# A change to a kernel

A Trainium2 kernel in Tile for eight cores. Each change is traced through the code before it is run; then its result is given, and at the end why.

## The inputs

From the reference program:

~~~python
D_MODEL = 1024
BATCH = 1
SEQ = 512
DEPTH = 1
GRID_W = 64
CTX_LEN = 256
HEAD_DIM = 64
NA_WIDTH = D_MODEL // 2
NA_HEADS = NA_WIDTH // HEAD_DIM
NA_ROWS = 8
NA_COLS = 16
CONV_CH = D_MODEL // 4
CONV_K = 3
FOURIER_WIDTH = D_MODEL - NA_WIDTH - CONV_CH
FOURIER_GROUPS = 4
FOURIER_GROUP_DIM = FOURIER_WIDTH // FOURIER_GROUPS
IN_WIDTH = 3 * NA_WIDTH + 3 * CONV_CH + FOURIER_WIDTH
N_EXPERTS = 16
CAPACITY_FACTOR = 2
EXPERT_HIDDEN = 256 * (-(-8 * D_MODEL // (3 * 256)))
N_MOD = 6
RMS_EPS = 1e-6
NEG_INF = -1e30
kernel_name = 'hybrid_na_conv_fourier_ec_block'
_drawn_inputs = setup_float32
def setup_float32(seed: int = 0) -> dict:
    key = jax.random.key(0)
    ks = jax.random.split(key, 20)
    d = D_MODEL
    nrm = lambda k, shape, s: jax.random.normal(k, shape, jnp.float32) * s
    return {
        'x': nrm(ks[0], (BATCH, SEQ, d), 1.0),
        'c': nrm(ks[1], (BATCH, d), 1.0),
        'ctx': nrm(ks[2], (BATCH, CTX_LEN, d), 1.0),
        'c_ctx': nrm(ks[3], (d,), 1.0),
        'w_mod': nrm(ks[4], (DEPTH, d, N_MOD * d), 0.5 * d ** -0.5),
        'b_mod': nrm(ks[5], (DEPTH, N_MOD * d), 0.02),
        'g_pre_mix': 1.0 + nrm(ks[6], (DEPTH, d), 0.05),
        'g_post_mix': 1.0 + nrm(ks[7], (DEPTH, d), 0.05),
        'g_pre_ffn': 1.0 + nrm(ks[8], (DEPTH, d), 0.05),
        'g_post_ffn': 1.0 + nrm(ks[9], (DEPTH, d), 0.05),
        'w_in': nrm(ks[10], (DEPTH, d, IN_WIDTH), d ** -0.5),
        'rpb': nrm(ks[11], (DEPTH, NA_HEADS, 2 * NA_ROWS - 1, 2 * NA_COLS - 1), 0.1),
        'conv_w': nrm(ks[12], (DEPTH, CONV_K, CONV_CH), CONV_K ** -0.5),
        'g_mix_out': 1.0 + nrm(ks[13], (DEPTH, d), 0.05),
        'w_out': nrm(ks[14], (DEPTH, d, d), d ** -0.5),
        'w_router': nrm(ks[15], (DEPTH, d, N_EXPERTS), d ** -0.5),
        'w_gate': nrm(ks[16], (DEPTH, N_EXPERTS, d, EXPERT_HIDDEN), d ** -0.5),
        'w_up': nrm(ks[17], (DEPTH, N_EXPERTS, d, EXPERT_HIDDEN), d ** -0.5),
        'w_down': nrm(ks[18], (DEPTH, N_EXPERTS, EXPERT_HIDDEN, d), EXPERT_HIDDEN ** -0.5),
    }
def setup_float32(seed=0):
    import zlib
    import numpy as np
    out = dict(_drawn_inputs(seed))
    spreads = {}
    factors = {'g_post_ffn': 3.803, 'rpb': 2.994}
    for name, (base, spread) in spreads.items():
        noise = np.random.default_rng([zlib.crc32(name.encode()), seed]).standard_normal(out[name].shape)
        drawn = base * np.exp(spread * noise) if base else spread * noise
        out[name] = jnp.asarray(drawn.astype(out[name].dtype))
    for name, factor in factors.items():
        out[name] = (out[name] * factor).astype(out[name].dtype)
    return out
def setup_inputs():
    return {k: jnp.asarray(v).astype(jnp.bfloat16) for k, v in setup_float32(0).items()}
~~~

## The kernel

This version passes the check below. Parts that the changes do not touch are left out, as marked.

~~~python
import numpy as np
import concourse.bass as bass
from concourse import mybir
BF = mybir.dt.bfloat16
F32 = mybir.dt.float32
ALU = mybir.AluOpType
ACTF = mybir.ActivationFunctionType
AX = mybir.AxisListType
EPS = 1e-6
TINY = 1e-37
def input_shard_spec():
    a = ("core_a", "core_b", "hbm")
    return {
        "w_mod": (None, None, a),
        "w_gate": (None, a, None, None),
        "w_up": (None, a, None, None),
        "w_down": (None, a, None, None),
        "rpb": (None, a, None, None),
        "conv_w": (None, None, a),
    }
def _constants():
    p = np.arange(128)
# ... lines 23 to 32 left out
    cl = p // 8
# ... lines 34 to 36 left out
    for v, c0 in enumerate((0, 16, 48)):
# ... lines 38 to 44 left out
    for rk in range(8):
        ohr[rk - r + 7, rk, p] = 1.0
    return cf, dft, mask.reshape(128, 768), ohr.reshape(15, 1024)
def kernel(tc, ins, outs):
    import ml_dtypes
    nc = tc.nc
    V, A, T, G, SP = nc.vector, nc.scalar, nc.tensor, nc.gpsimd, nc.sync
# ... lines 52 to 56 left out
    pid = nc.partition_id()
    groups = [list(range(8))]
    def bc(ap, shape):
        return ap.to_broadcast(shape)
    from contextlib import ExitStack
    es = ExitStack()
    with es:
        ARENA = 54 * 1024
        NS = 37
        RING = es.enter_context(tc.sbuf_pool(name="ring", bufs=1))
        AR = es.enter_context(tc.sbuf_pool(name="arena", bufs=1))
        PS = es.enter_context(tc.psum_pool(name="ps", bufs=1))
        placed = {False: [], True: []}
        def al(name, shape, dt, a, b, top=False):
            size = int(np.prod(shape[1:])) * (4 if dt == F32 else 2)
            size = -(-size // 32) * 32
            off = 0
            for o, s in sorted((o, s) for o, s, pa, pb in placed[top] if not (pb < a or b < pa)):
                if o - off >= size:
                    break
                off = max(off, o + s)
            assert off + size <= (NS * 4096 if top else ARENA), (name, off + size)
            placed[top].append((off, size, a, b))
            if top:
                return RING.tile(list(shape), dt, name=name, tag=name, offset=NS * 4096 - off - size)
            return AR.tile(list(shape), dt, name=name, tag=name, offset=off)
        def ps(shape=(128, 512), dt=F32, acc=False):
            return PS.tile(list(shape), dt, name="ps", tag="acc" if acc else "ps", bufs=1 if acc else 7)
        END = 99
        bar = tc.no_sync_barrier
        def warm(n, src):
            p_ = ps()
            for _ in range(n):
                T.matmul(p_[:], idb[:], src, start=True, stop=True)
            bar()
        idf = al("idf", [128, 128], F32, 0, END)
        idb = al("idb", [128, 128], BF, 0, END)
        ones = al("ones", [128, 128], F32, 0, END)
        gmat = al("gmat", [128, 128], F32, 0, 6)
        epsc = al("epsc", [128, 1], F32, 0, END)
        dmy = al("dmy", [128, 1], F32, 0, END)
        io64 = al("io64", [64, 64], F32, 0, END)
        vec = al("vec", [128, 104], F32, 0, 6)
        vecc = al("vecc", [128, 16], F32, 0, 6)
        modall = al("modall", [128, 8, 12], F32, 0, 6)
        YR = al("YR", [128, 8, 64], F32, 0, 5.2)
# ... lines 103 to 106 left out
        x1 = al("x1", [128, 8, 64], F32, 0, END)
        GA = al("GA", [128, 8], F32, 0, 6)
        two = al("two", [128, 1], F32, 0, 6)
        wrf = al("wrf", [128, 8, 16], F32, 0, 6)
        vst0 = al("vst0", [16, 128], BF, 0, 0, top=True)
        vstA = al("vstA", [56, 128], BF, 0, 0, top=True)
        vstB = al("vstB", [35, 128], BF, 0, 3)
        wmod = al("wmod", [128, 8, 768], BF, 0, 0, top=True)
        rpbs = al("rpbs", [15, 31], BF, 0, 0, top=True)
        ohrs = al("ohrs", [15, 8, 128], BF, 0, 0, top=True)
        onh = al("onh", [128, 16], F32, 0, 0)
        msk = al("msk", [128, 3, 256], BF, 0, 2, top=True)
        xr = al("xr", [128, 6, 1024], BF, 0, 2, top=True)
        w = al("w", [128, 8, 352], BF, 0, 2, top=True)
        cfs = al("cfs", [128, 1024], F32, 0, 4)
# ... lines 122 to 125 left out
        wmv = ins["w_mod"][0].rearrange("(t p) f -> p t f", p=128)
        G.memset(idf[:], 0.0)
        G.affine_select(out=idf[:], in_=idf[:], compare_op=ALU.not_equal, fill=1.0, base=0, pattern=[[-1, 128]], channel_multiplier=1)
        bar()
        SP.dma_start(out=vst0[0:8, :], in_=rows(ins["c"][0]))
        A.dma_start(out=vst0[8:16, :], in_=rows(ins["c_ctx"]))
        A.dma_start(out=wmod[:], in_=wmv)
        SP.dma_start(out=rpbs[:], in_=ins["rpb"][0, 0])
        SP.dma_start(out=ohrs[:], in_=ohr_d[:, :].rearrange("d (k p) -> d k p", k=8))
        SP.dma_start(out=xr[:, 0:4, :], in_=ins["x"][0].rearrange("(i p) d -> p i d", p=128))
        SP.dma_start(out=vstA[0:48, :], in_=rows(ins["b_mod"][0]))
        SP.dma_start(out=vstA[48:56, :], in_=rows(ins["g_pre_mix"][0]))
        win = ins["w_in"][0].rearrange("(t p) f -> p t f", p=128)
        for g in range(3):
            SP.dma_start(out=w[:, :, 64 * g:64 * g + 64], in_=win[:, :, bass.ds(pid * 64 + 512 * g, 64)])
        SP.dma_start(out=w[:, :, 192:256], in_=win[:, :, bass.ds((pid // 2) * 64 + 2304, 64)])
        for g in range(3):
            SP.dma_start(out=w[:, :, 256 + 32 * g:288 + 32 * g], in_=win[:, :, bass.ds(pid * 32 + 1536 + 256 * g, 32)])
        SP.dma_start(out=xr[:, 4:6, :], in_=ins["ctx"][0].rearrange("(i p) d -> p i d", p=128))
        for i, nm in enumerate(("g_post_mix", "g_pre_ffn", "g_post_ffn")):
            G.dma_start(out=vstB[8 * i:8 * i + 8, :], in_=rows(ins[nm][0]))
        gm = ins["g_mix_out"][0]
        G.dma_start(out=vstB[24:32, 0:64], in_=gm[0:512].rearrange("(r p) -> r p", p=64))
        G.dma_start(out=vstB[24:32, 64:96], in_=gm[512:768].rearrange("(r p) -> r p", p=32))
        G.dma_start(out=vstB[24:32, 96:128], in_=gm[768:1024].rearrange("(r p) -> r p", p=32))
        G.dma_start(out=vstB[32:35, 0:32], in_=ins["conv_w"][0])
        SP.dma_start(out=msk[:], in_=mask_d[:, :].rearrange("p (v f) -> p v f", v=3))
        SP.dma_start(out=dfts[:], in_=dft_d[bass.ds(pid % 2, 1), :, :].rearrange("a p f -> (a p) f"))
        SP.dma_start(out=wrb[:], in_=ins["w_router"][0].rearrange("(t p) e -> p t e", p=128))
        cfd = SP.dma_start(out=cfs[:], in_=cf_d[:, :])
        stream = [cfd]
        def wdma(out, in_):
            d = SP.dma_start(out=out, in_=in_)
            if len(stream) >= 3:
                tc.add_manual_dep(
                    d.ins, stream[-3].ins.name,
                    mybir.DependencyInfo(mybir.DependencyClass.Sync, mybir.DependencyReason.DATA),
                    reason="bounded depth of the weight stream",
                )
            stream.append(d)
        nslot = [0]
        def slot(shape, n=1):
            i = nslot[0]
            nslot[0] += n
            return RING.tile(shape, BF, name=f"wt{i}", tag=f"wt{i}", offset=(i % NS) * 4096)
        wov = ins["w_out"][0]
        wo = slot([128, 8, 1024], 4)
        SP.dma_start(out=wo[0:64], in_=wov[0:512].rearrange("(r p) d -> p r d", p=64))
        wdma(wo[64:96], wov[512:768].rearrange("(r p) d -> p r d", p=32))
        wdma(wo[96:128], wov[768:1024].rearrange("(r p) d -> p r d", p=32))
        NC = 11
        gt, ut, dt_, db = {}, {}, {}, {}
        jobs = []
        def load(store, key, shape, part, view):
            def job():
                t = slot(shape)
                wdma(t[:] if part is None else t[:, :part, :], view)
                store[key] = t
            jobs.append(job)
        def pump(upto):
            while jobs and nslot[0] < upto:
                jobs.pop(0)()
        def stream_expert(e):
            gv = ins["w_gate"][0, e].rearrange("(t p) f -> p t f", p=128)
            uv = ins["w_up"][0, e].rearrange("(t p) f -> p t f", p=128)
            dv = ins["w_down"][0, e].rearrange("(t p) d -> p t d", p=128)
            for ci in range(NC):
                j = 256 * ci
                for store, view in ((gt, gv), (ut, uv)):
                    load(store, (e, ci), [128, 8, 256], None, view[:, :, j:j + 256])
                if e == 0:
                    load(dt_, ci, [128, 2, 1024], None, dv[:, 2 * ci:2 * ci + 2, :])
            if e == 1:
                for cb in range(4):
                    for f0 in range(0, 22, 8):
                        f1 = min(22, f0 + 8)
                        load(db, (cb, f0 // 8), [128, 8, 256], f1 - f0, dv[:, f0:f1, cb * 256:cb * 256 + 256])
        stream_expert(0)
        stream_expert(1)
        pump(NS - 15)
        V.memset(epsc[:], EPS)
        A.activation(dmy[:], epsc[:], ACTF.Exp)
        V.tensor_copy(idb[:], idf[:])
        V.memset(ones[:], 1.0 / 1024)
        V.memset(two[:], 2.0 / 1024)
        V.memset(gmat[:], 0.0)
        V.memset(gmat[0:64, 0:64], 1.0 / 512)
        V.memset(gmat[64:96, 64:96], 1.0 / 256)
        V.memset(gmat[96:128, 96:128], 1.0 / 256)
        G.memset(onh[:], 1.0)
        G.affine_select(out=onh[:], in_=onh[:], compare_op=ALU.is_ge, fill=0.0, base=0, pattern=[[-8, 16]], channel_multiplier=1)
        G.affine_select(out=onh[:], in_=onh[:], compare_op=ALU.is_ge, fill=0.0, base=7, pattern=[[8, 16]], channel_multiplier=-1)
        G.iota(io64[:], pattern=[[1, 64]], base=0, channel_multiplier=0, allow_small_or_imprecise_dtypes=True)
        natrow = al("natrow", [128, 512], F32, 0, 5.3)
        natc = al("natc", [128, 8], F32, 0, 5.3)
        G.iota(natrow[:].rearrange("p (c r) -> p c r", r=8), pattern=[[1, 64], [64, 8]], base=0, channel_multiplier=0, allow_small_or_imprecise_dtypes=True)
        G.iota(natc[:], pattern=[[8, 8]], base=0, channel_multiplier=0, allow_small_or_imprecise_dtypes=True)
        eT = al("eT", [128, 8, 48], BF, 0, 0, top=True)
        V.memset(eT[:], 0.0)
        bar()
        pvt = ps((128, 16), BF)
        T.transpose(pvt[:], vst0[:], idb[0:16, 0:16])
        V.tensor_copy(vecc[:], pvt[:])
        ex = al("ex", [128, 16], F32, 0, 0)
        A.activation(ex[:], vecc[:], ACTF.Exp, scale=-1.0)
        V.tensor_scalar(ex[:], ex[:], 1.0, None, ALU.add)
        V.reciprocal(ex[:], ex[:])
        sil = al("sil", [128, 16], F32, 0, 0)
        V.tensor_tensor(sil[:], vecc[:], ex[:], ALU.mult)
        s4 = al("s4", [128, 8, 4], BF, 0, 0)
        sv = sil[:].rearrange("p (c t) -> p t c", c=2)
        V.tensor_copy(s4[:, :, 0:2], sv)
        V.tensor_tensor(s4[:, :, 2:4], sv, s4[:, :, 0:2], ALU.subtract)
        bar()
        pe_ = ps((128, 8, 31))
        for rk in range(8):
            T.matmul(pe_[:, rk, :], ohrs[:, rk, :], rpbs[:], start=True, stop=True)
        V.tensor_copy(eT[:, :, 8:39], pe_[:])
        bacc_ = al("bacc", [128, 32, 8], BF, 0, 2, top=True)
        def shift(cl):
            s = 15 - cl
            src = eT[:, :, s:s + 32].rearrange("p r j -> p j r")
            if cl == 0:
                V.tensor_scalar(bacc_[:], src, onh[:, 0:1], None, ALU.mult)
            else:
                V.scalar_tensor_tensor(bacc_[:], src, onh[:, cl:cl + 1], bacc_[:], ALU.mult, ALU.add)
        for cl in range(8):
            shift(cl)
        bar()
        pm = ps((128, 6, 4))
        for b in range(6):
            for k in range(8):
                T.matmul(pm[:, b, :], wmod[:, k, b * 128:(b + 1) * 128], s4[:, k, :], start=(k == 0), stop=(k == 7))
        pms = al("pms", [128, 6, 4], F32, 0, 0)
        V.tensor_copy(pms[:], pm[:])
        modl = al("modl", [128, 6, 2], F32, 0, 1)
        V.tensor_tensor(modl[:], pms[:, :, 0:2], pms[:, :, 2:4], ALU.add)
        bar()
        Y = al("Y", [128, 512], F32, 3, 5)
        with tc.collective(replica_groups=groups, shared_outs=[modall[:], YR[:]], sems=2) as cc:
            inc = cc.remote_dma_broadcast_einops(
                modall[:], modl[:].rearrange("p b c -> p (b c)"), remote_sem=cc.sems[0], repeat="R p f -> S p R f")
            cc.wait_inc(cc.sems[0], inc, acquire=[modall[:]])
            for cl in range(8, 16):
                shift(cl)
            pvt = ps((128, 56), BF)
            T.transpose(pvt[:], vstA[:], idb[0:56, 0:56])
            V.tensor_copy(vec[:, 0:56], pvt[:])
            bmod, gpre = vec[:, 0:48], vec[:, 48:56]
# ... lines 275 to 293 left out
            wl = al("wl", [128, 8, 352], BF, 1, 3.4, top=True)
            wch = al("wch", [128, 8, 128], BF, 1, 3.1, top=True)
            wcl = al("wcl", [128, 8, 128], BF, 1, 3.1, top=True)
            for k in range(8):
                A.activation(wh[:, k, :], w[:, k, :], ACTF.Copy, scale=a1[:, 0, k:k + 1])
                V.scalar_tensor_tensor(wl[:, k, :], w[:, k, :], a1[:, 0, k:k + 1], wh[:, k, :], ALU.mult, ALU.subtract)
                G.tensor_scalar(wch[:, k, :], w[:, k, 64:192], a1[:, 1, k:k + 1], None, ALU.mult)
            for k in range(0, 8, 2):
                pt = ps((128, 2, 256), BF)
                for kk in range(2):
# ... lines 304 to 307 left out
            ss = al("ss", [128, 6], F32, 1, 2, top=True)
            rs = al("rs", [128, 6], F32, 1, 2, top=True)
            R = al("R", [128, 768], F32, 1, 3.4, top=True)
            for i in range(6):
                A.activation(junk[:], xr[:, i, :], ACTF.Square, accum_out=ss[:, i:i + 1])
            for k in range(8):
                V.scalar_tensor_tensor(wcl[:, k, :], w[:, k, 64:192], a1[:, 1, k:k + 1], wch[:, k, :], ALU.mult, ALU.subtract)
            shl = al("shl", [128, 8, 2, 2], BF, 1, 2, top=True)
            V.tensor_copy(shl[:, :, :, 0], mod[:, 0:8, :])
            V.tensor_tensor(shl[:, :, :, 1], mod[:, 0:8, :], shl[:, :, :, 0], ALU.subtract)
            A.activation(rs[:], ss[:], ACTF.Sqrt, bias=epsc[:], scale=1.0 / 1024)
            A.activation(dmy[:], rs[:, 0:1], ACTF.Exp, scale=0.0)
            bar()
            BB = al("BB", [128, 3, 256], BF, 2, 4)
            V.tensor_tensor(
                BB[:], bc(bacc_[:].rearrange("p j r -> p (j r)").unsqueeze(1), [128, 3, 256]), msk[:], ALU.add)
            cols = ((0, 128, 0), (128, 256, 0), (256, 352, 0), (64, 192, 1))
            pg = {}
            def project(gi):
                c0, c1, which = cols[gi]
                n = c1 - c0
                pp = ps((128, 256 if which else 512))
                hi, lo, src = (wch, wcl, cT) if which else (wh, wl, xT)
                o0 = 0 if which else c0
                for k in range(8):
                    T.matmul(pp[0:n, :], hi[:, k, o0:o0 + n], src[:, k, :], start=(k == 0), stop=False)
                    T.matmul(pp[0:n, :], lo[:, k, o0:o0 + n], src[:, k, :], start=False, stop=(k == 7))
                pg[gi] = pp
                bar()
# ... lines 337 to 344 left out
            vcT = al("vcT", [64, 256], F32, 3, 4)
            fT = al("fT", [64, 512], F32, 3, 4, top=True)
            project(0)
            project(3)
            for t in (kT, vT):
                G.memset(t[:, 0:64], 0.0)
                G.memset(t[:, 576:640], 0.0)
# ... lines 352 to 357 left out
                n = c1 - c0
                V.tensor_reduce(bias[0:n, gi:gi + 1], pb[0:n, gi, :], AX.X, ALU.add)
            bar()
            project(1)
            V.reciprocal(rs[:], rs[:])
            pr = ps()
            for i in range(4):
# ... lines 365 to 381 left out
                fT[:].rearrange("p (r c) -> p c r", r=8), tB[64:128, :].rearrange("p (c r) -> p c r", r=8),
                ACTF.Identity, bias=bias[64:128, 1:2])
            bar()
            V.tensor_tensor(tC[:], pg[2][0:96, :], R[0:96, 0:512], ALU.mult)
            xm = al("xm", [128, 8, 64], BF, 3, END)
            G.tensor_copy(xm[:], xT[:, :, bass.ds(pid * 64, 64)])
            G.tensor_copy(wrf[:], wrb[:])
# ... lines 389 to 393 left out
            cw = vec[0:32, 88:91]
            bar()
            pS = []
            for b in range(4):
                p_ = ps()
                T.matmul(p_[:, 0:256], qT[:, b * 128:(b + 1) * 128], kT[:, b * 128:b * 128 + 256], start=True, stop=False)
                T.matmul(p_[:, 0:256], idb[:], BB[:, (0, 1, 1, 2)[b], :], start=False, stop=True)
                T.matmul(p_[:, 256:512], qT[:, b * 128:(b + 1) * 128], kcT[:], start=True, stop=True)
                pS.append(p_)
            pv = ps((128, 7, 64))
            for jx in range(5):
                T.transpose(pv[:, jx, :], vT[:, jx * 128:(jx + 1) * 128], idf[0:64, 0:64])
            for jx in range(2):
                T.transpose(pv[:, 5 + jx, :], vcT[:, jx * 128:(jx + 1) * 128], idf[0:64, 0:64])
            pd = ps((128, 4, 64))
            for a in range(4):
                T.matmul(pd[:, a, :], fT[:, a * 128:(a + 1) * 128], dfts[:], start=True, stop=True)
            bar()
# ... lines 412 to 429 left out
            def top(b):
                V.tensor_reduce(mx[b][:], pS[b][:], AX.X, ALU.max, negate=True)
                A.activation(sS[b][:], pS[b][:], ACTF.Exp, bias=mx[b][:], accum_out=sm[b][:])
                bar()
            def norm(b):
                V.reciprocal(sm[b][:], sm[b][:])
                V.tensor_scalar(sS[b][:], sS[b][:], sm[b][:], None, ALU.mult)
                bar()
# ... lines 438 to 440 left out
            def attend(b):
                pT = pTs[b] = ps()
                for c in range(4):
                    T.transpose(pT[:, c * 128:(c + 1) * 128], sS[b][:, c * 128:(c + 1) * 128], idf[:])
                bar()
            def evac(b):
                (V.tensor_copy if b == 0 else A.copy)(sTs[b][:], pTs[b][:])
                bar()
            def values(b):
                for c, vi in enumerate((b, b + 1, 5, 6)):
                    T.matmul(pna[:, b * 128:(b + 1) * 128], vk[:, vi, :], sTs[b][:, c * 128:(c + 1) * 128], start=(c == 0), stop=(c == 3))
                bar()
            top(0)
            V.tensor_copy(vk[:], pv[:])
            top(1)
            norm(0)
            attend(0)
            top(2)
            norm(1)
            evac(0)
# ... lines 461 to 507 left out
        HG = al("HG", [64, 8, 1024], BF, 5, 6)
        AF = al("AF", [64, 8, 2], F32, 5, 7)
        with tc.collective(replica_groups=groups, shared_outs=[AF[:], HG[:]], sems=2) as cc:
            def ot(v):
                return bc(v.unsqueeze(1), [128, 8, 64])
            def od(v):
                return bc(v.unsqueeze(2), [128, 8, 64])
            V.tensor_tensor(G1[:], mod[:, 16:24, 0], gpost, ALU.mult)
            V.scalar_tensor_tensor(A2[:], mod[:, 32:40, 0], 1.0, gpf, ALU.add, ALU.mult)
            V.tensor_tensor(GA[:], G1[:], A2[:], ALU.mult)
            V.tensor_copy(SH2[:], mod[:, 24:32, 0])
            V.tensor_tensor(G2[:], mod[:, 40:48, 0], gpo, ALU.mult)
            xA = al("xA", [128, 8, 64], F32, 5, 5.2)
            xsq = al("xsq", [128, 8, 64], F32, 5, 5.1)
            V.tensor_tensor(xA[:], xm[:], od(A2[:]), ALU.mult)
            A.activation(xsq[:], xm[:], ACTF.Square)
# ... lines 524 to 532 left out
            A.copy(xr_[:], px_[:])
            def colsum(src, col):
                p_ = ps((64, 1))
                for d in range(8):
                    T.matmul(p_[:], src[:, d, :], col, start=(d == 0), stop=(d == 7))
                return p_
            p_ = colsum(xsq, ones[:, 0:1])
            sxx = al("sxx", [64, 1], F32, 5, 6)
            A.copy(sxx[:], p_[:])
            xAT = al("xAT", [64, 1024], F32, 5, 6)
            for q in range(2):
                p_ = ps((64, 512))
                for dd in range(4):
                    T.transpose(p_[:, dd * 128:(dd + 1) * 128], xA[:, 4 * q + dd, :], idf[:])
                A.copy(xAT[:, q * 512:q * 512 + 512], p_[:])
            natd = al("natd", [128, 1], F32, 4, 5)
            pt64 = ps((64, 1))
            T.matmul(pt64[:], natrow[0:1, 0:64], ones[0:1, 0:1], start=True, stop=True)
            for hh in range(2):
                A.activation(natd[hh * 64:hh * 64 + 64, 0:1], pt64[:], ACTF.Copy, scale=1024.0)
            V.tensor_scalar(natc[:], natc[:], natd[:, 0:1], None, ALU.add)
            bar()
            warm(12, wo[:, 0, 0:512])
            sq = al("sq", [128, 8, 64], F32, 5.15, 5.45)
            sr = al("sr", [128, 64], F32, 5.15, 5.2)
            rgr = al("rgr", [128, 64], F32, 5.15, 5.3)
# ... lines 559 to 565 left out
            A.activation(rgr[:], pq[:], ACTF.Sqrt, bias=epsc[:])
            V.reciprocal(rgr[:], rgr[:])
            bar()
            warm(7, wo[:, 0, 0:512])
            V.tensor_tensor(yn[:], yn[:], ot(rgr[:]), ALU.mult)
            A.copy(yhl[:, 0], yn[:])
            V.tensor_tensor(yhl[:, 1], yn[:], yhl[:, 0], ALU.subtract)
            bar()
            mt = al("mt", [128, 8, 512], BF, 5.2, 6)
            for r in range(8):
                V.tensor_scalar(mt[:, r, :], natrow[:], natc[:, r:r + 1], -TINY, ALU.is_lt, ALU.mult)
            po = ps((128, 8, 64), acc=True)
            for h in range(2):
                for d in range(8):
                    for r in range(8):
# ... lines 581 to 589 left out
            V.tensor_tensor(x1[:], po[:], od(G1[:]), ALU.mult)
            V.tensor_tensor(uA[:], x1[:], od(A2[:]), ALU.mult)
            A.activation(usq[:], x1[:], ACTF.Square)
            V.tensor_tensor(ux[:], x1[:], xm[:], ALU.mult)
            bar()
            spo = colsum(sq, ones[:, 0:1])
            rg = al("rg", [64, 1], F32, 5.4, END)
            A.activation(rg[:], spo[:], ACTF.Sqrt, bias=epsc[0:64])
            suu = colsum(usq, ones[:, 0:1])
            pl = ps((64, 16))
            for d in range(8):
                T.matmul(pl[:], uA[:, d, :], wrf[:, d, :], start=(d == 0), stop=(d == 7))
            sux = colsum(ux, two[:, 0:1])
            bar()
            pUT = []
            for q in range(2):
                p_ = ps((64, 512))
                for dd in range(4):
                    T.transpose(p_[:, dd * 128:(dd + 1) * 128], uA[:, 4 * q + dd, :], idf[:])
                pUT.append(p_)
            bar()
            ms = al("ms", [64, 1], F32, 5.6, 6)
            rc1 = al("rc1", [64, 1], F32, 5.6, 6)
            lg = al("lg", [64, 16], F32, 5.6, 6)
            lm = al("lm", [64, 1], F32, 5.6, 6)
            aff = al("aff", [64, 16], F32, 5, 6)
            ls = al("ls", [64, 1], F32, 5.6, 6)
            V.reciprocal(rg[:], rg[:])
            V.tensor_copy(lm[:], sux[:])
            V.scalar_tensor_tensor(ms[:], suu[:], rg[:], lm[:], ALU.mult, ALU.add)
            V.scalar_tensor_tensor(ms[:], ms[:], rg[:], sxx[:], ALU.mult, ALU.add)
# ... lines 621 to 642 left out
            bar()
            acol = al("acol", [128, 8], F32, 6, 6)
            for e in range(2):
                A.copy(acol[e * 64:(e + 1) * 64, :], AF[:, :, e])
            pa = ps()
            for r in range(8):
                for e in range(2):
# ... lines 650 to 652 left out
            bar()
            warm(16, mt[:, 0, :])
            rank = al("rank", [128, 8], F32, 6, 6)
            jk = al("jk", [128, 512], BF, 6, 6)
            for r in range(8):
                V.scalar_tensor_tensor(
                    jk[:], pa[:], acol[:, r:r + 1], mt[:, r, :], ALU.subtract, ALU.is_gt, accum_out=rank[:, r:r + 1])
            rk2 = al("rk2", [64, 2, 8], F32, 6, 6)
            S = al("S", [64, 2, 8, 64], BF, 6, 7)
            xsT = al("xsT", [128, 2, 8, 64], BF, 6, END)
            Sg = al("Sg", [64, 8, 2, 64], BF, 6, 7)
            def select(e):
                V.tensor_tensor(
                    S[:, e], bc(io64[:].unsqueeze(1), [64, 8, 64]), bc(rk2[:, e, :].unsqueeze(2), [64, 8, 64]), ALU.is_equal)
            def gather(e):
                px = ps((128, 8, 64))
                for d in range(8):
                    for r in range(8):
                        T.matmul(px[:, d, :], HG[:, r, d * 128:(d + 1) * 128], S[:, e, r, :], start=(r == 0), stop=(r == 7))
                V.tensor_tensor(xsT[:, e], px[:], od(SH2[:]), ALU.add)
                bar()
            V.tensor_copy(rk2[:, 0, :], rank[0:64, :])
            select(0)
            A.copy(rk2[:, 1, :], rank[64:128, :])
            select(1)
            bar()
            gather(0)
            for e in range(2):
                G.tensor_tensor(Sg[:, :, e, :], S[:, e], bc(AF[:, :, e].unsqueeze(2), [64, 8, 64]), ALU.mult)
            gather(1)
        pump(10 ** 6)
        OG = [al(f"OG{cb}", [128, 8, 256], BF, 7, END) for cb in range(4)]
        SGm = al("SGm", [128, 8, 64], BF, 7, END)
# ... lines 686 to 693 left out
        def gate_up(e, ci):
            pgu = ps((128, 2, 2, 64))
            for wi, store in enumerate((gt, ut)):
                t = store[e, ci]
                for f in range(2):
                    for k in range(8):
                        T.matmul(pgu[:, wi, f, :], t[:, k, f * 128:(f + 1) * 128], xsT[:, e, k, :], start=(k == 0), stop=(k == 7))
            sl = slr[ci % 2]
            A.activation(sl[:], pgu[:, 0], ACTF.Silu)
            hid = hidr[ci % 2][:] if e == 0 else hid1[:, 2 * ci:2 * ci + 2, :]
            V.tensor_tensor(hid, sl[:], pgu[:, 1], ALU.mult)
            return hid
# ... lines 706 to 719 left out
        with tc.collective(replica_groups=groups, shared_outs=[t[:] for t in OG] + [SGm[:]], sems=9) as cc:
            pD0 = ps((128, 8, 64), acc=True)
            def down0(ci, hid):
                t = dt_[ci]
                for f in range(2):
                    for d in range(8):
                        T.matmul(pD0[:, d, :], t[:, f, d * 128:(d + 1) * 128], hid[:, f, :], start=(ci == 0 and f == 0 and d == 0), stop=(ci == NC - 1 and f == 1 and d == 7))
            hid = gate_up(0, 0)
            for ci in range(NC):
                nxt = gate_up(0, ci + 1) if ci + 1 < NC else None
                down0(ci, hid)
                hid = nxt
                if ci == 2:
                    pst = ps((128, 8, 64), BF)
                    for r in range(8):
                        T.transpose(pst[:, r, :], Sg[:, r, :, :].rearrange("p e s -> p (e s)"), idb[0:64, 0:64])
# ... lines 736 to 772 left out
        O = slot([64, 8, 1024], 4)
# ... lines 774 to 788 left out
~~~

## The check

Each version is built for the chip and then run in the instruction-level simulator with its race detector on. The run must end, and the outputs must be finite and agree with the reference within bounds. A version can fail by a data race, a semaphore race, a deadlock, NaN or inf, wrong values, a read of memory that it has not written, or a refusal by the build. The simulator fills memory that was never written with NaN and refuses most reads of bytes that still belong to an earlier tile. Tile gives a tile its slot at its first write; tiles of one tag take their slots in the order in which the code first writes them, while other ready work may be reordered; a deadlock over slots is found when the kernel is built.

## Change 1, to the kernel above

~~~diff
--- before.py
+++ after.py
@@ -63,6 +63,7 @@
     with es:
         ARENA = 54 * 1024
         NS = 37
+        TOP = 15
         RING = es.enter_context(tc.sbuf_pool(name="ring", bufs=1))
         AR = es.enter_context(tc.sbuf_pool(name="arena", bufs=1))
         PS = es.enter_context(tc.psum_pool(name="ps", bufs=1))
@@ -75,7 +76,7 @@
                 if o - off >= size:
                     break
                 off = max(off, o + s)
-            assert off + size <= (NS * 4096 if top else ARENA), (name, off + size)
+            assert off + size <= (TOP * 4096 if top else ARENA), (name, off + size)
             placed[top].append((off, size, a, b))
             if top:
                 return RING.tile(list(shape), dt, name=name, tag=name, offset=NS * 4096 - off - size)
@@ -114,8 +115,8 @@
         wmod = al("wmod", [128, 8, 768], BF, 0, 0, top=True)
         rpbs = al("rpbs", [15, 31], BF, 0, 0, top=True)
         ohrs = al("ohrs", [15, 8, 128], BF, 0, 0, top=True)
-        onh = al("onh", [128, 16], F32, 0, 0)
-        msk = al("msk", [128, 3, 256], BF, 0, 2, top=True)
+        dsel = al("dsel", [128, 16 * 136], BF, 0, 0, top=True)
+        msk = al("msk", [128, 3, 256], BF, 0, 3.4, top=True)
         xr = al("xr", [128, 6, 1024], BF, 0, 2, top=True)
         w = al("w", [128, 8, 352], BF, 0, 2, top=True)
         cfs = al("cfs", [128, 1024], F32, 0, 4)
@@ -129,7 +130,9 @@
         bar()
         SP.dma_start(out=vst0[0:8, :], in_=rows(ins["c"][0]))
         A.dma_start(out=vst0[8:16, :], in_=rows(ins["c_ctx"]))
-        A.dma_start(out=wmod[:], in_=wmv)
+        bar()
+        A.dma_start(out=wmod[:, 0:4], in_=wmv[:, 0:4])
+        A.dma_start(out=wmod[:, 4:8], in_=wmv[:, 4:8])
         SP.dma_start(out=rpbs[:], in_=ins["rpb"][0, 0])
         SP.dma_start(out=ohrs[:], in_=ohr_d[:, :].rearrange("d (k p) -> d k p", k=8))
         SP.dma_start(out=xr[:, 0:4, :], in_=ins["x"][0].rearrange("(i p) d -> p i d", p=128))
@@ -138,10 +141,6 @@
         win = ins["w_in"][0].rearrange("(t p) f -> p t f", p=128)
         for g in range(3):
             SP.dma_start(out=w[:, :, 64 * g:64 * g + 64], in_=win[:, :, bass.ds(pid * 64 + 512 * g, 64)])
-        SP.dma_start(out=w[:, :, 192:256], in_=win[:, :, bass.ds((pid // 2) * 64 + 2304, 64)])
-        for g in range(3):
-            SP.dma_start(out=w[:, :, 256 + 32 * g:288 + 32 * g], in_=win[:, :, bass.ds(pid * 32 + 1536 + 256 * g, 32)])
-        SP.dma_start(out=xr[:, 4:6, :], in_=ins["ctx"][0].rearrange("(i p) d -> p i d", p=128))
         for i, nm in enumerate(("g_post_mix", "g_pre_ffn", "g_post_ffn")):
             G.dma_start(out=vstB[8 * i:8 * i + 8, :], in_=rows(ins[nm][0]))
         gm = ins["g_mix_out"][0]
@@ -149,6 +148,73 @@
         G.dma_start(out=vstB[24:32, 64:96], in_=gm[512:768].rearrange("(r p) -> r p", p=32))
         G.dma_start(out=vstB[24:32, 96:128], in_=gm[768:1024].rearrange("(r p) -> r p", p=32))
         G.dma_start(out=vstB[32:35, 0:32], in_=ins["conv_w"][0])
+        V.memset(epsc[:], EPS)
+        A.activation(dmy[:], epsc[:], ACTF.Exp)
+        V.tensor_copy(idb[:], idf[:])
+        V.memset(ones[:], 1.0 / 1024)
+        V.memset(two[:], 2.0 / 1024)
+        V.memset(gmat[:], 0.0)
+        V.memset(gmat[0:64, 0:64], 1.0 / 512)
+        V.memset(gmat[64:96, 64:96], 1.0 / 256)
+        V.memset(gmat[96:128, 96:128], 1.0 / 256)
+        G.memset(dsel[:], 0.0)
+        G.tensor_copy(dsel[:].rearrange("p (c x) -> p c x", x=136)[:, :, 0:8], idb[:].rearrange("p (c i) -> p c i", i=8))
+        G.iota(io64[:], pattern=[[1, 64]], base=0, channel_multiplier=0, allow_small_or_imprecise_dtypes=True)
+        natrow = al("natrow", [128, 512], F32, 0, 5.3)
+        natc = al("natc", [128, 8], F32, 0, 5.3)
+        G.iota(natrow[:].rearrange("p (c r) -> p c r", r=8), pattern=[[1, 64], [64, 8]], base=0, channel_multiplier=0, allow_small_or_imprecise_dtypes=True)
+        G.iota(natc[:], pattern=[[8, 8]], base=0, channel_multiplier=0, allow_small_or_imprecise_dtypes=True)
+        eT = al("eT", [128, 8, 48], BF, 0, 0, top=True)
+        V.memset(eT[:], 0.0)
+        bar()
+        pvt = ps((128, 16), BF)
+        T.transpose(pvt[:], vst0[:], idb[0:16, 0:16])
+        V.tensor_copy(vecc[:], pvt[:])
+        ex = al("ex", [128, 16], F32, 0, 0)
+        A.activation(ex[:], vecc[:], ACTF.Exp, scale=-1.0)
+        V.tensor_scalar(ex[:], ex[:], 1.0, None, ALU.add)
+        V.reciprocal(ex[:], ex[:])
+        sil = al("sil", [128, 16], F32, 0, 0)
+        V.tensor_tensor(sil[:], vecc[:], ex[:], ALU.mult)
+        s4 = al("s4", [128, 8, 4], BF, 0, 0)
+        sv = sil[:].rearrange("p (c t) -> p t c", c=2)
+        V.tensor_copy(s4[:, :, 0:2], sv)
+        V.tensor_tensor(s4[:, :, 2:4], sv, s4[:, :, 0:2], ALU.subtract)
+        bar()
+        pe_ = ps((128, 8, 31))
+        for rk in range(8):
+            T.matmul(pe_[:, rk, :], ohrs[:, rk, :], rpbs[:], start=True, stop=True)
+        V.tensor_copy(eT[:, :, 8:39], pe_[:])
+        pbb = ps((128, 32, 8), acc=True)
+        def shift(cl):
+            s = 15 - cl
+            T.matmul(
+                pbb[:], dsel[:, cl * 128:cl * 128 + 128], eT[:, :, s:s + 32].rearrange("p r j -> p j r"),
+                start=(cl == 0), stop=(cl == 15))
+        for cl in range(8):
+            shift(cl)
+        bar()
+        pm = ps((128, 6, 4))
+        for k in range(8):
+            for b in range(6):
+                T.matmul(
+                    pm[:, b, :], wmod[:, k, b * 128:(b + 1) * 128], s4[:, k, :],
+                    start=(k == 0 and b == 0), stop=(k == 7 and b == 5))
+        pms = al("pms", [128, 6, 4], F32, 0, 0)
+        V.tensor_copy(pms[:], pm[:])
+        modl = al("modl", [128, 6, 2], F32, 0, 1)
+        modi = V.tensor_tensor(modl[:], pms[:, :, 0:2], pms[:, :, 2:4], ALU.add)
+        bar()
+        Y = al("Y", [128, 512], F32, 3, 5)
+        first = SP.dma_start(out=w[:, :, 192:256], in_=win[:, :, bass.ds((pid // 2) * 64 + 2304, 64)])
+        for g in range(3):
+            SP.dma_start(out=w[:, :, 256 + 32 * g:288 + 32 * g], in_=win[:, :, bass.ds(pid * 32 + 1536 + 256 * g, 32)])
+        tc.add_manual_dep(
+            first.ins, modi.ins.name,
+            mybir.DependencyInfo(mybir.DependencyClass.Sync, mybir.DependencyReason.DATA),
+            reason="the exchange of the modulation goes first",
+        )
+        SP.dma_start(out=xr[:, 4:6, :], in_=ins["ctx"][0].rearrange("(i p) d -> p i d", p=128))
         SP.dma_start(out=msk[:], in_=mask_d[:, :].rearrange("p (v f) -> p v f", v=3))
         SP.dma_start(out=dfts[:], in_=dft_d[bass.ds(pid % 2, 1), :, :].rearrange("a p f -> (a p) f"))
         SP.dma_start(out=wrb[:], in_=ins["w_router"][0].rearrange("(t p) e -> p t e", p=128))
@@ -202,72 +268,14 @@
                         load(db, (cb, f0 // 8), [128, 8, 256], f1 - f0, dv[:, f0:f1, cb * 256:cb * 256 + 256])
         stream_expert(0)
         stream_expert(1)
-        pump(NS - 15)
-        V.memset(epsc[:], EPS)
-        A.activation(dmy[:], epsc[:], ACTF.Exp)
-        V.tensor_copy(idb[:], idf[:])
-        V.memset(ones[:], 1.0 / 1024)
-        V.memset(two[:], 2.0 / 1024)
-        V.memset(gmat[:], 0.0)
-        V.memset(gmat[0:64, 0:64], 1.0 / 512)
-        V.memset(gmat[64:96, 64:96], 1.0 / 256)
-        V.memset(gmat[96:128, 96:128], 1.0 / 256)
-        G.memset(onh[:], 1.0)
-        G.affine_select(out=onh[:], in_=onh[:], compare_op=ALU.is_ge, fill=0.0, base=0, pattern=[[-8, 16]], channel_multiplier=1)
-        G.affine_select(out=onh[:], in_=onh[:], compare_op=ALU.is_ge, fill=0.0, base=7, pattern=[[8, 16]], channel_multiplier=-1)
-        G.iota(io64[:], pattern=[[1, 64]], base=0, channel_multiplier=0, allow_small_or_imprecise_dtypes=True)
-        natrow = al("natrow", [128, 512], F32, 0, 5.3)
-        natc = al("natc", [128, 8], F32, 0, 5.3)
-        G.iota(natrow[:].rearrange("p (c r) -> p c r", r=8), pattern=[[1, 64], [64, 8]], base=0, channel_multiplier=0, allow_small_or_imprecise_dtypes=True)
-        G.iota(natc[:], pattern=[[8, 8]], base=0, channel_multiplier=0, allow_small_or_imprecise_dtypes=True)
-        eT = al("eT", [128, 8, 48], BF, 0, 0, top=True)
-        V.memset(eT[:], 0.0)
-        bar()
-        pvt = ps((128, 16), BF)
-        T.transpose(pvt[:], vst0[:], idb[0:16, 0:16])
-        V.tensor_copy(vecc[:], pvt[:])
-        ex = al("ex", [128, 16], F32, 0, 0)
-        A.activation(ex[:], vecc[:], ACTF.Exp, scale=-1.0)
-        V.tensor_scalar(ex[:], ex[:], 1.0, None, ALU.add)
-        V.reciprocal(ex[:], ex[:])
-        sil = al("sil", [128, 16], F32, 0, 0)
-        V.tensor_tensor(sil[:], vecc[:], ex[:], ALU.mult)
-        s4 = al("s4", [128, 8, 4], BF, 0, 0)
-        sv = sil[:].rearrange("p (c t) -> p t c", c=2)
-        V.tensor_copy(s4[:, :, 0:2], sv)
-        V.tensor_tensor(s4[:, :, 2:4], sv, s4[:, :, 0:2], ALU.subtract)
-        bar()
-        pe_ = ps((128, 8, 31))
-        for rk in range(8):
-            T.matmul(pe_[:, rk, :], ohrs[:, rk, :], rpbs[:], start=True, stop=True)
-        V.tensor_copy(eT[:, :, 8:39], pe_[:])
-        bacc_ = al("bacc", [128, 32, 8], BF, 0, 2, top=True)
-        def shift(cl):
-            s = 15 - cl
-            src = eT[:, :, s:s + 32].rearrange("p r j -> p j r")
-            if cl == 0:
-                V.tensor_scalar(bacc_[:], src, onh[:, 0:1], None, ALU.mult)
-            else:
-                V.scalar_tensor_tensor(bacc_[:], src, onh[:, cl:cl + 1], bacc_[:], ALU.mult, ALU.add)
-        for cl in range(8):
-            shift(cl)
-        bar()
-        pm = ps((128, 6, 4))
-        for b in range(6):
-            for k in range(8):
-                T.matmul(pm[:, b, :], wmod[:, k, b * 128:(b + 1) * 128], s4[:, k, :], start=(k == 0), stop=(k == 7))
-        pms = al("pms", [128, 6, 4], F32, 0, 0)
-        V.tensor_copy(pms[:], pm[:])
-        modl = al("modl", [128, 6, 2], F32, 0, 1)
-        V.tensor_tensor(modl[:], pms[:, :, 0:2], pms[:, :, 2:4], ALU.add)
-        bar()
-        Y = al("Y", [128, 512], F32, 3, 5)
+        pump(NS - TOP)
         with tc.collective(replica_groups=groups, shared_outs=[modall[:], YR[:]], sems=2) as cc:
             inc = cc.remote_dma_broadcast_einops(
                 modall[:], modl[:].rearrange("p b c -> p (b c)"), remote_sem=cc.sems[0], repeat="R p f -> S p R f")
             cc.wait_inc(cc.sems[0], inc, acquire=[modall[:]])
             for cl in range(8, 16):
                 shift(cl)
+            BB = al("BB", [128, 3, 256], BF, 0, 4)
             pvt = ps((128, 56), BF)
             T.transpose(pvt[:], vstA[:], idb[0:56, 0:56])
             V.tensor_copy(vec[:, 0:56], pvt[:])
@@ -294,10 +302,14 @@
             wl = al("wl", [128, 8, 352], BF, 1, 3.4, top=True)
             wch = al("wch", [128, 8, 128], BF, 1, 3.1, top=True)
             wcl = al("wcl", [128, 8, 128], BF, 1, 3.1, top=True)
-            for k in range(8):
-                A.activation(wh[:, k, :], w[:, k, :], ACTF.Copy, scale=a1[:, 0, k:k + 1])
-                V.scalar_tensor_tensor(wl[:, k, :], w[:, k, :], a1[:, 0, k:k + 1], wh[:, k, :], ALU.mult, ALU.subtract)
-                G.tensor_scalar(wch[:, k, :], w[:, k, 64:192], a1[:, 1, k:k + 1], None, ALU.mult)
+            for c0, c1 in ((0, 192), (192, 352)):
+                for k in range(8):
+                    A.activation(wh[:, k, c0:c1], w[:, k, c0:c1], ACTF.Copy, scale=a1[:, 0, k:k + 1])
+                    V.scalar_tensor_tensor(
+                        wl[:, k, c0:c1], w[:, k, c0:c1], a1[:, 0, k:k + 1], wh[:, k, c0:c1], ALU.mult, ALU.subtract)
+                    if c0 == 0:
+                        G.tensor_scalar(wch[:, k, :], w[:, k, 64:192], a1[:, 1, k:k + 1], None, ALU.mult)
+                bar()
             for k in range(0, 8, 2):
                 pt = ps((128, 2, 256), BF)
                 for kk in range(2):
@@ -308,19 +320,20 @@
             ss = al("ss", [128, 6], F32, 1, 2, top=True)
             rs = al("rs", [128, 6], F32, 1, 2, top=True)
             R = al("R", [128, 768], F32, 1, 3.4, top=True)
-            for i in range(6):
+            junk2 = al("junk2", [128, 1024], BF, 1, 2, top=True)
+            for i in range(4):
                 A.activation(junk[:], xr[:, i, :], ACTF.Square, accum_out=ss[:, i:i + 1])
             for k in range(8):
                 V.scalar_tensor_tensor(wcl[:, k, :], w[:, k, 64:192], a1[:, 1, k:k + 1], wch[:, k, :], ALU.mult, ALU.subtract)
+            for i in range(4, 6):
+                V.scalar_tensor_tensor(junk2[:], xr[:, i, :], 1.0, xr[:, i, :], ALU.mult, ALU.mult, accum_out=ss[:, i:i + 1])
+            bar()
             shl = al("shl", [128, 8, 2, 2], BF, 1, 2, top=True)
             V.tensor_copy(shl[:, :, :, 0], mod[:, 0:8, :])
             V.tensor_tensor(shl[:, :, :, 1], mod[:, 0:8, :], shl[:, :, :, 0], ALU.subtract)
             A.activation(rs[:], ss[:], ACTF.Sqrt, bias=epsc[:], scale=1.0 / 1024)
             A.activation(dmy[:], rs[:, 0:1], ACTF.Exp, scale=0.0)
             bar()
-            BB = al("BB", [128, 3, 256], BF, 2, 4)
-            V.tensor_tensor(
-                BB[:], bc(bacc_[:].rearrange("p j r -> p (j r)").unsqueeze(1), [128, 3, 256]), msk[:], ALU.add)
             cols = ((0, 128, 0), (128, 256, 0), (256, 352, 0), (64, 192, 1))
             pg = {}
             def project(gi):
@@ -345,6 +358,7 @@
             vcT = al("vcT", [64, 256], F32, 3, 4)
             fT = al("fT", [64, 512], F32, 3, 4, top=True)
             project(0)
+            project(1)
             project(3)
             for t in (kT, vT):
                 G.memset(t[:, 0:64], 0.0)
@@ -358,7 +372,6 @@
                 n = c1 - c0
                 V.tensor_reduce(bias[0:n, gi:gi + 1], pb[0:n, gi, :], AX.X, ALU.add)
             bar()
-            project(1)
             V.reciprocal(rs[:], rs[:])
             pr = ps()
             for i in range(4):
@@ -382,6 +395,8 @@
                 fT[:].rearrange("p (r c) -> p c r", r=8), tB[64:128, :].rearrange("p (c r) -> p c r", r=8),
                 ACTF.Identity, bias=bias[64:128, 1:2])
             bar()
+            V.tensor_tensor(
+                BB[:], bc(pbb[:].rearrange("p j r -> p (j r)").unsqueeze(1), [128, 3, 256]), msk[:], ALU.add)
             V.tensor_tensor(tC[:], pg[2][0:96, :], R[0:96, 0:512], ALU.mult)
             xm = al("xm", [128, 8, 64], BF, 3, END)
             G.tensor_copy(xm[:], xT[:, :, bass.ds(pid * 64, 64)])
@@ -394,17 +409,23 @@
             cw = vec[0:32, 88:91]
             bar()
             pS = []
-            for b in range(4):
+            def score(b):
                 p_ = ps()
                 T.matmul(p_[:, 0:256], qT[:, b * 128:(b + 1) * 128], kT[:, b * 128:b * 128 + 256], start=True, stop=False)
                 T.matmul(p_[:, 0:256], idb[:], BB[:, (0, 1, 1, 2)[b], :], start=False, stop=True)
                 T.matmul(p_[:, 256:512], qT[:, b * 128:(b + 1) * 128], kcT[:], start=True, stop=True)
                 pS.append(p_)
+                bar()
+            score(0)
+            score(1)
             pv = ps((128, 7, 64))
             for jx in range(5):
                 T.transpose(pv[:, jx, :], vT[:, jx * 128:(jx + 1) * 128], idf[0:64, 0:64])
             for jx in range(2):
                 T.transpose(pv[:, 5 + jx, :], vcT[:, jx * 128:(jx + 1) * 128], idf[0:64, 0:64])
+            bar()
+            score(2)
+            score(3)
             pd = ps((128, 4, 64))
             for a in range(4):
                 T.matmul(pd[:, a, :], fT[:, a * 128:(a + 1) * 128], dfts[:], start=True, stop=True)
@@ -451,9 +472,9 @@
                     T.matmul(pna[:, b * 128:(b + 1) * 128], vk[:, vi, :], sTs[b][:, c * 128:(c + 1) * 128], start=(c == 0), stop=(c == 3))
                 bar()
             top(0)
-            V.tensor_copy(vk[:], pv[:])
             top(1)
             norm(0)
+            V.tensor_copy(vk[:], pv[:])
             attend(0)
             top(2)
             norm(1)
@@ -517,7 +538,7 @@
             V.tensor_tensor(GA[:], G1[:], A2[:], ALU.mult)
             V.tensor_copy(SH2[:], mod[:, 24:32, 0])
             V.tensor_tensor(G2[:], mod[:, 40:48, 0], gpo, ALU.mult)
-            xA = al("xA", [128, 8, 64], F32, 5, 5.2)
+            xA = al("xA", [128, 8, 64], F32, 5, 5.3)
             xsq = al("xsq", [128, 8, 64], F32, 5, 5.1)
             V.tensor_tensor(xA[:], xm[:], od(A2[:]), ALU.mult)
             A.activation(xsq[:], xm[:], ACTF.Square)
@@ -540,11 +561,6 @@
             sxx = al("sxx", [64, 1], F32, 5, 6)
             A.copy(sxx[:], p_[:])
             xAT = al("xAT", [64, 1024], F32, 5, 6)
-            for q in range(2):
-                p_ = ps((64, 512))
-                for dd in range(4):
-                    T.transpose(p_[:, dd * 128:(dd + 1) * 128], xA[:, 4 * q + dd, :], idf[:])
-                A.copy(xAT[:, q * 512:q * 512 + 512], p_[:])
             natd = al("natd", [128, 1], F32, 4, 5)
             pt64 = ps((64, 1))
             T.matmul(pt64[:], natrow[0:1, 0:64], ones[0:1, 0:1], start=True, stop=True)
@@ -552,7 +568,7 @@
                 A.activation(natd[hh * 64:hh * 64 + 64, 0:1], pt64[:], ACTF.Copy, scale=1024.0)
             V.tensor_scalar(natc[:], natc[:], natd[:, 0:1], None, ALU.add)
             bar()
-            warm(12, wo[:, 0, 0:512])
+            warm(4, wo[:, 0, 0:512])
             sq = al("sq", [128, 8, 64], F32, 5.15, 5.45)
             sr = al("sr", [128, 64], F32, 5.15, 5.2)
             rgr = al("rgr", [128, 64], F32, 5.15, 5.3)
@@ -566,7 +582,13 @@
             A.activation(rgr[:], pq[:], ACTF.Sqrt, bias=epsc[:])
             V.reciprocal(rgr[:], rgr[:])
             bar()
-            warm(7, wo[:, 0, 0:512])
+            pxt = []
+            for q in range(2):
+                p_ = ps((64, 512))
+                for dd in range(4):
+                    T.transpose(p_[:, dd * 128:(dd + 1) * 128], xA[:, 4 * q + dd, :], idf[:])
+                pxt.append(p_)
+            warm(3, wo[:, 0, 0:512])
             V.tensor_tensor(yn[:], yn[:], ot(rgr[:]), ALU.mult)
             A.copy(yhl[:, 0], yn[:])
             V.tensor_tensor(yhl[:, 1], yn[:], yhl[:, 0], ALU.subtract)
@@ -574,6 +596,8 @@
             mt = al("mt", [128, 8, 512], BF, 5.2, 6)
             for r in range(8):
                 V.tensor_scalar(mt[:, r, :], natrow[:], natc[:, r:r + 1], -TINY, ALU.is_lt, ALU.mult)
+            for q in range(2):
+                A.copy(xAT[:, q * 512:q * 512 + 512], pxt[q][:])
             po = ps((128, 8, 64), acc=True)
             for h in range(2):
                 for d in range(8):
@@ -590,16 +614,24 @@
             V.tensor_tensor(x1[:], po[:], od(G1[:]), ALU.mult)
             V.tensor_tensor(uA[:], x1[:], od(A2[:]), ALU.mult)
             A.activation(usq[:], x1[:], ACTF.Square)
-            V.tensor_tensor(ux[:], x1[:], xm[:], ALU.mult)
             bar()
             spo = colsum(sq, ones[:, 0:1])
             rg = al("rg", [64, 1], F32, 5.4, END)
             A.activation(rg[:], spo[:], ACTF.Sqrt, bias=epsc[0:64])
-            suu = colsum(usq, ones[:, 0:1])
             pl = ps((64, 16))
             for d in range(8):
                 T.matmul(pl[:], uA[:, d, :], wrf[:, d, :], start=(d == 0), stop=(d == 7))
-            sux = colsum(ux, two[:, 0:1])
+            bar()
+            sru = al("sru", [128, 64], F32, 5.4, 5.5)
+            srx = al("srx", [128, 64], F32, 5.4, 5.5)
+            V.tensor_tensor(ux[:], x1[:], xm[:], ALU.mult)
+            V.tensor_reduce(sru[:], usq[:].rearrange("p r t -> p t r"), AX.X, ALU.add)
+            V.reciprocal(rg[:], rg[:])
+            V.tensor_reduce(srx[:], ux[:].rearrange("p r t -> p t r"), AX.X, ALU.add)
+            suu = ps((64, 1))
+            T.matmul(suu[:], sru[:], ones[:, 0:1], start=True, stop=True)
+            sux = ps((64, 1))
+            T.matmul(sux[:], srx[:], two[:, 0:1], start=True, stop=True)
             bar()
             pUT = []
             for q in range(2):
@@ -608,13 +640,13 @@
                     T.transpose(p_[:, dd * 128:(dd + 1) * 128], uA[:, 4 * q + dd, :], idf[:])
                 pUT.append(p_)
             bar()
+            warm(14, mt[:, 0, :])
             ms = al("ms", [64, 1], F32, 5.6, 6)
             rc1 = al("rc1", [64, 1], F32, 5.6, 6)
             lg = al("lg", [64, 16], F32, 5.6, 6)
             lm = al("lm", [64, 1], F32, 5.6, 6)
             aff = al("aff", [64, 16], F32, 5, 6)
             ls = al("ls", [64, 1], F32, 5.6, 6)
-            V.reciprocal(rg[:], rg[:])
             V.tensor_copy(lm[:], sux[:])
             V.scalar_tensor_tensor(ms[:], suu[:], rg[:], lm[:], ALU.mult, ALU.add)
             V.scalar_tensor_tensor(ms[:], ms[:], rg[:], sxx[:], ALU.mult, ALU.add)
@@ -643,7 +675,7 @@
             bar()
             acol = al("acol", [128, 8], F32, 6, 6)
             for e in range(2):
-                A.copy(acol[e * 64:(e + 1) * 64, :], AF[:, :, e])
+                V.tensor_copy(acol[e * 64:(e + 1) * 64, :], AF[:, :, e])
             pa = ps()
             for r in range(8):
                 for e in range(2):
@@ -653,10 +685,10 @@
             bar()
             warm(16, mt[:, 0, :])
             rank = al("rank", [128, 8], F32, 6, 6)
-            jk = al("jk", [128, 512], BF, 6, 6)
+            jk = [al(f"jk{i}", [128, 512], BF, 6, 6) for i in range(2)]
             for r in range(8):
                 V.scalar_tensor_tensor(
-                    jk[:], pa[:], acol[:, r:r + 1], mt[:, r, :], ALU.subtract, ALU.is_gt, accum_out=rank[:, r:r + 1])
+                    jk[r % 2][:], pa[:], acol[:, r:r + 1], mt[:, r, :], ALU.subtract, ALU.is_gt, accum_out=rank[:, r:r + 1])
             rk2 = al("rk2", [64, 2, 8], F32, 6, 6)
             S = al("S", [64, 2, 8, 64], BF, 6, 7)
             xsT = al("xsT", [128, 2, 8, 64], BF, 6, END)
@@ -679,7 +711,6 @@
             gather(0)
             for e in range(2):
                 G.tensor_tensor(Sg[:, :, e, :], S[:, e], bc(AF[:, :, e].unsqueeze(2), [64, 8, 64]), ALU.mult)
-            gather(1)
         pump(10 ** 6)
         OG = [al(f"OG{cb}", [128, 8, 256], BF, 7, END) for cb in range(4)]
         SGm = al("SGm", [128, 8, 64], BF, 7, END)
@@ -729,6 +760,8 @@
                 nxt = gate_up(0, ci + 1) if ci + 1 < NC else None
                 down0(ci, hid)
                 hid = nxt
+                if ci == 1:
+                    gather(1)
                 if ci == 2:
                     pst = ps((128, 8, 64), BF)
                     for r in range(8):
~~~

### Trace

1. Hunks in order.
 - `TOP = 15`: the top assert becomes `TOP * 4096` = 61440 bytes.
 - `onh` goes, `dsel` [128, 2176] BF arrives (top, 0..0), and `msk` lives to 3.4.
 - `wmod` loads in two halves after a `bar()`; the set-up block moves up; part of the `w` loads and `xr[:, 4:6]` move down behind a manual dependency on `modi`.
 - `bacc_` becomes PSUM tile `pbb` (tag "acc"); `pm` loops k outside b.
 - `BB` is placed at 0..4 and written in phase 3.
 - `wh`/`wl` are cut at column 192; two squares move to VectorE with `junk2`.
 - `project(1)` precedes `project(3)`; `score` interleaves with `pv`; `vk` is copied later.
 - `xA` lives to 5.3; its transposes move and `pxt` holds two banks; warm counts change.
 - `sru`/`srx` replace two column sums; `rg`'s reciprocal moves up.
 - `acol` moves to VectorE; `jk` doubles; `gather(1)` moves into the collective that shares `OG` and `SGm`, after `ci == 1`.

2. Top space, phase 0. Sizes in order: 256, 256, 12288, 64, 2048, 4352, 1536, 12288, 5632, 768. `msk` lands at 19264, `xr` at 20800, `w` at 33088, and `eT` ends at 39488. In phase 1 the larger printed tiles are `wl` 5632, `wch` and `wcl` 2048 each, `R` 3072 and `junk2` 2048, beside `wh`, `xT`, `cT` and `junk`, whose allocations are left out. With 5632, 8192, 4096 and 2048 for those, live bytes come to about 54400. The low gap of 19264 takes `xT`, `cT`, `junk`, `wch` and `wcl` (18432), and the rest from 38720 reaches 55104. That stays under 61440 by more than 5 KiB. `pump(NS - TOP)` still stops at slot 22, the lower edge of the top region.

3. Is `dsel` the right selector? 16 blocks at step 136, width 8, receive `idb` columns 8c..8c+7, so `dsel[8c+i, 136c+i] = 1`. The slice for cl starts at 128cl, so block c = cl lands at m = 8cl + i, its own partition.
 - cl=0: m = 0..7. cl=8: m = 64..71. cl=15: m = 120..127.
 - Block cl+1 begins at 8cl+136, past 127; block cl-1 ends at 8cl-129, at most -9.
 Sixteen accumulating matmuls therefore give row m the window s = 15 - m//8, as `onh` did. `s + 32` runs from 47 down to 32, inside 48. `eT` is memset whole, then columns 8..38 are filled. Both operands are BF, and the moving side has 256 columns.

4. PSUM for `pbb`: 32*8*4 = 1024 bytes, one bank, start at cl=0 and stop at cl=15, with only its own matmuls in the bank. Tag "acc" has one slot; the later printed users, `po` and `pD0`, come after the BB add, its only printed reader. An acc tile in an unseen line before that add cannot be excluded. BB's add takes one PSUM input (`pbb`) and one SBUF input (`msk`), so VectorE's single-PSUM-input limit holds. The add is issued in phase 3 before `score(0)` reads BB, and `msk` now lives to 3.4.

5. `pm` with start only at (k=0, b=0). Does b=1 accumulate old data? The Trainium skill's PSUM page says a first_mm clears the written-bits of the whole 2 KiB bank in the quadrants written, and M is 128, so all four quadrants are clear. Then b=1..5 at k=0 overwrite disjoint columns and k=1..7 add. `pD0` already uses this idiom, and no second first_mm hits that bank. Values are unchanged.

6. Manual dependency: `first` waits on `modi`, in the argument order of `wdma`. `modi` needs `pms`, `wmod` (A queue), `s4` and `vst0` (SP and A, earlier). Does anything it needs sit behind `first` on SP? `rpbs` and `ohrs` are issued earlier as well, so there is no cycle. Later SP loads are only delayed. `w[:, :, 192:352]` is still written before the second column pass reads it.

7. Squares: `(xr * 1.0) * xr` with `accum_out` into F32 columns 4 and 5. The rank code uses the same accumulator form to count `is_gt` hits, so it sums. The four ScalarE columns plus these two fill all six before `Sqrt`.

8. PSUM slots in the middle. `project` 0, 1, 3 hold three tiles, then `pb` and `pr`; the total equals the old order's. Scores and `pv`, `pd` make six as before, and each `top(b)` frees its score. `vk` is copied before `attend(0)`, freeing `pv`. `pxt` holds two with `warm` a third. The tail holds `pl`, `suu`, `sux`, two `pUT` and a `warm`: six of seven, with `spo` freed by the Sqrt.

9. Column sums: `sru[p,t]` sums `usq` over r; the matmul against `ones` sums partitions, giving the same [64,1]. `srx` with `two` matches. `rg`'s reciprocal still follows its Sqrt and precedes its use in `ms`. `xA` extended to 5.3 gains a conflict only with tiles starting after 5.2, because `mt` at 5.2 already conflicted under the closed interval. Arena growth is therefore small.

10. `gather(1)` reads `HG`, allocated `5, 6`, but now inside phase 7, where `OG` (16 KiB), `SGm` and the hidden-layer tiles are placed. HG's 16 KiB counts as free for them, so overlap is likely. Can a phase-7 tile overwrite HG early? Tile gives a slot at first write and frees the old tile only after all its accessors, so an overlapping first write waits for `gather(1)`. Peers write OG only after this core's ready signal, which concerns the new tile.

11. Can that wait form a cycle? Suppose the `sl` tile of `gate_up(0, 0)` overlaps HG. Then `sl` waits for `gather(1)`, and `down0(0)` waits for `sl`. `gather(1)` needs `HG`, `S` and a "ps" slot after three `pgu` tiles: four of seven. It reads nothing from `down0`, and no printed `bar()` stands between the collective's entry and the gather, so its matmuls are ready work that can go ahead. The first later bar is the gather's own. The unseen lines before the collective and inside it could add a constraint; none printed does. `S` and `AF` live to 7. SH2's lifetime is left out.

12. `xsT[:, 1]` is written by `gather(1)` before any expert-1 `gate_up`, since expert 0 runs to `ci = 10` first. `acol` on VectorE copies SBUF partitions 0..63 to a start at 64 with a single input, which is legal. `jk` alternates throwaway tiles.

13. Weighing: arithmetic, selectors, written-bits and printed slot orders hold. The riskiest access is `gather(1)` reading `HG` after its declared phase. It is closed by release after the last accessor, provided the scheduler can take the gather ahead of blocked work; a slot deadlock at build is the main alternative, with the left-out acc users second. The forecast is a pass, with moderate confidence.

Verdict before the run: it passes the check (chance of passing: 62 in 100).

### Result

The version deadlocked.

~~~text
concourse.bass_interp.DeadlockException: Deadlock detected!
Tile wt49_1340 (needed by I-1341, InstDMACopy from kernel.py::224) is waiting for a slot of tag 'wt49' (without tag= or offset=, a tile's tag is its name) of pool 'ring' (bufs=1); live tiles on the bytes of that tag's free slots: wt12_304.
Tile wt50_1342 (needed by I-1343, InstDMACopy from kernel.py::224) is waiting for a slot of tag 'wt50' (without tag= or offset=, a tile's tag is its name) of pool 'ring' (bufs=1); live tiles on the bytes of that tag's free slots: wt13_306.
Tile wt51_1344 (needed by I-1345, InstDMACopy from kernel.py::224) is waiting for a slot of tag 'wt51' (without tag= or offset=, a tile's tag is its name) of pool 'ring' (bufs=1); live tiles on the bytes of that tag's free slots: wt14_308.
If tiles on the same bytes must be live at the same time, give one of them other bytes, for example with offset= or a larger ring window.
Core 0, ins I-1347, InstDMACopy from kernel.py::224 deadlocked waiting for instruction I-1341, InstDMACopy from kernel.py::224 to complete in instruction I-1347
Core 0, ins I-1349, InstDMACopy from kernel.py::224 deadlocked waiting for instruction I-1343, InstDMACopy from kernel.py::224 to complete in instruction I-1349
Core 0, ins I-1365, InstDMACopy from kernel.py::224 deadlocked waiting for instruction I-1359, InstDM
~~~

## Trying a fix

By `(i % NS) * 4096`, wt49, wt50 and wt51 lie on wt12, wt13 and wt14, which are `dt_[2]`, `gt[0, 3]` and `ut[0, 3]`. Their readers are `down0(2)` and `gate_up(0, 3)`, first issued in iteration ci = 2. `pump(10 ** 6)` has already put the loads of wt49 to wt51 in program order. Change 1 moved `gather(1)` after it, at the end of iteration ci = 1, and brought its closing `bar()` along. That barrier holds the readers behind the loads, while the loads wait for the readers. I-1347 and I-1349 follow through the three-deep manual dependency; the message is cut at I-1365. wt48 lies on wt11, read before the barrier, which fits. The repair tried here keeps this gather free of a barrier; `gather(0)` precedes the pump and can keep its own. No other printed barrier follows the pump.

~~~diff
--- before.py
+++ after.py
@@ -703,5 +703,4 @@
                         T.matmul(px[:, d, :], HG[:, r, d * 128:(d + 1) * 128], S[:, e, r, :], start=(r == 0), stop=(r == 7))
                 V.tensor_tensor(xsT[:, e], px[:], od(SH2[:]), ALU.add)
-                bar()
             V.tensor_copy(rk2[:, 0, :], rank[0:64, :])
             select(0)
@@ -710,4 +709,5 @@
             bar()
             gather(0)
+            bar()
             for e in range(2):
                 G.tensor_tensor(Sg[:, :, e, :], S[:, e], bc(AF[:, :, e].unsqueeze(2), [64, 8, 64]), ALU.mult)
~~~

With no barrier after the pump, `down0(2)` and `gate_up(0, 3)` can be issued and free wt12 to wt14, so the weight stream moves on. No tile, byte total or PSUM count changes, and data dependencies still order `gather(1)` before expert 1. `HG` read beside phase-7 tiles is still ordered by tile release. The remaining risk is a race or wrong value in the rest of the large change, hidden until now because the build stopped first. Chance of passing: 77 in 100.

The patched version passed the check.

The run confirms that the moved `bar()` closed the cycle, and that the rest of change 1 meets the check; the patched version was not run on a chip. It cures the fault and gives up only the ordering limit behind `gather(1)`, since `gather(0)` keeps its barrier. The forecast's "With no barrier after the pump" guesses at left-out lines: only the printed ones show none. No other printed place needs mending.

## Why change 1 failed

The rule that decides the case is that `tc.no_sync_barrier` places everything written before it in its block, loads included, ahead of everything written after it in that block. No printed line states this; the point at which the ring stops fits it, and so does the pass. Before the change `gather(1)` and its barrier stood above `pump(10 ** 6)`. The build stops while the instructions are being ordered, so no program exists and nothing reaches a chip.

The trace in hindsight. Step 11 went wrong. It looked for a barrier before the gather and noted "The first later bar is the gather's own", without asking what that barrier holds back. The printed code gave the parts to doubt it: `pump(10 ** 6)` stands above the loop, `bar()` is in `gather`, and `dt_[2]` sits in a slot that the ring reuses. For the same reason "printed slot orders hold" in step 13 is false, and "none printed does" in step 11 can hold only for the wait on `HG`: for the ring, the gather's own `bar()` is such a printed constraint.

Step 2 checked only where the early pump stops. No step placed the late pump against the moved barrier or ran the ring past its 37 slots. Step 1 listed `gather(1)` as moved, yet its `bar()` was not followed to the loads above it.

The HG overlap of steps 10 and 11 was a false lead: the patched version still calls `gather(1)` at the same place with `HG` at `5, 6`, and passes. The space sum of step 2, given its assumed sizes for left-out tiles, and the bank count of step 11 recount correctly.

To carry over. When a helper that contains a scheduling barrier moves below code that has already issued a ring of prefetch loads, list which loads wait for slots whose last reader now stands after the barrier; one such load closes a cycle.
